# A change to a kernel

A Trainium2 kernel in Tile. Each change is traced through the code before it is run; then its result is given, and at the end why.

## The inputs

From the reference program:

~~~python
D_MODEL = 1024
BATCH = 1
SEQ = 256
DEPTH = 2
N_EVEN = (DEPTH + 1) // 2
N_ODD = DEPTH // 2
A_WIDTH = D_MODEL // 2
A_GROUP = 128
A_GROUPS = A_WIDTH // A_GROUP
A_CHUNK = 128
LN_EPS = 1e-5
B_WIDTH = D_MODEL // 2
B_HEAD = 64
B_HEADS = B_WIDTH // B_HEAD
LORA_W = 64
LORA_A = 64
LORA_G = 128
GN_EPS = 64e-5
SHIFT_W = 3 * B_WIDTH + LORA_W + LORA_A + LORA_G
EVEN_IN = 2 * A_WIDTH + SHIFT_W
C_HEAD = 64
C_HEADS = D_MODEL // C_HEAD
C_PATTERNS = ((128, 1), (512, 4), (2048, 16))
Q_BLOCK = 128
NEG_INF = -1e30
D_FF = 2816
CONV_WIDTH = 3
RMS_EPS = 1e-6
N_MIXERS = 2
N_HEADS = 8
HEAD_DIM = D_MODEL // N_HEADS
ATTN_WIDTH = N_HEADS * HEAD_DIM
BLOCK = 256
TOPK_BLOCKS = 3
QUERY_CHUNK = 32
D_FF_2 = int(math.ceil((8 * D_MODEL / 3) / 256) * 256)
N_ATTN_LAYERS = (DEPTH + 1) // 2
N_CONV_LAYERS = DEPTH // 2
EPS = 1e-6
_drawn_inputs = setup_inputs
def setup_inputs(seed=0):
    out = dict(first_inputs(seed))
    for name, value in second_inputs(seed + 1).items():
        if name != "x":
            out[name + "_2"] = value
    return out
def setup_inputs(seed=0):
    import zlib
    import numpy as np
    out = dict(_drawn_inputs(seed))
    spreads = {}
    factors = {'ev_ln_g': 6.084,
     'ev_ln_b': 5.54,
     'ev_b_s': 4.177,
     'ev_w2': 7.608,
     'ev_a0': 3.474,
     'ev_k_k': 8.0,
     'ev_k_a': 7.139,
     'ev_gn_g': 7.647,
     'ev_gn_b': 6.885,
     'od_norm': 8.0,
     'ff_norm': 3.044,
     'ff_conv_b': 3.024,
     'norm_mix_2': 4.675,
     'norm_ffn_2': 6.736,
     'q_gain_2': 8.0,
     'k_gain_2': 8.0}
    for name, (base, spread) in spreads.items():
        noise = np.random.default_rng([zlib.crc32(name.encode()), seed]).standard_normal(out[name].shape)
        drawn = base * np.exp(spread * noise) if base else spread * noise
        out[name] = __import__('jax').numpy.asarray(drawn.astype(out[name].dtype))
    for name, factor in factors.items():
        out[name] = (out[name] * factor).astype(out[name].dtype)
    return out
~~~

## The kernel

This version passes the check below. Parts that the changes do not touch are left out, as marked.

~~~python
import itertools
import math
from contextlib import ExitStack
from functools import partial
import concourse.bass as bass
import concourse.tile as tile
from concourse import mybir
from concourse._compat import with_exitstack
F32 = mybir.dt.float32
F32R = mybir.dt.float32r
AF = mybir.ActivationFunctionType
ALU = mybir.AluOpType
PSUM = bass.MemoryType.PSUM
D = 1024
T = 256
# ... lines 16 to 18 left out
UNIT = 1024
PER = 1
CHUNKS = 390
ADA_CHUNKS = 96
AHEAD = 4
# ... lines 24 to 32 stand in the diff
EV = 0
SOONI = 0
LAG = 3
AT = (2, 3)
XS = (1, 1, 2, 2, 2)
# ... lines 38 to 41 left out
GP = 0
# ... lines 43 to 51 left out
A = (16, 12, 40, 8)
AM = (8, 4, 8)
O = (20, 20, 18, 18)
COLS = [
    ("ev_norm", 8), ("ev_mu", 14), ("ev_a0", 4), ("ev_k_k", 4), ("ev_k_a", 4), ("ev_r_k", 4),
# ... lines 57 to 60 left out
NCOL = sum(n for _, n in COLS)
# ... lines 62 to 66 left out
BLK = 32
LEVELS = (32,)
DIAG = 128 * 128 + 128
CB = {n: i for i, n in enumerate(["ident", "bd64", "cols"])}
C0 = {n: i for i, n in enumerate(["tri", "nmask", "gate"] + [f"lv{s}" for s in LEVELS])}
class Kern:
# ... lines 73 to 97 left out
    def split_unit(self, pieces=1):
        nc, u = self.nc, self.nsplit
        c = u // PER
        while self.nchunk <= c:
            self.load_chunk()
        src = self.chunk_tiles[c][:, (u % PER) * UNIT:(u % PER + 1) * UNIT]
# ... lines 104 to 107 left out
        for i in range(pieces):
            w = slice(i * UNIT // pieces, (i + 1) * UNIT // pieces)
            self.split(hi[:, w], lo[:, w], src[:, w])
            yield
    def unit(self, u, ahead=4):
        total = CHUNKS * PER
        want = min(total, u + 1 + max(ahead + WSP - 5, 0))
        while self.nsplit < want:
            for _ in self.split_unit():
                pass
            while self.nchunk < CHUNKS and self.nchunk <= self.nsplit // PER + RAW - 1:
                self.load_chunk()
        return self.units.pop(u)
    def ada_setup(self):
# ... lines 122 to 124 left out
        nc.sync.dma_start(self.sc, self.ins["cvec"].to_broadcast([128, D]))
        self.sc_due = True
        self.mod = self.per.tile([128, 96], F32, tag="mod", name="mod")
    def ada_chunk(self):
# ... lines 129 to 136 left out
        for i in range(PER):
            f = a * PER + i
            w = t[:, i * UNIT:(i + 1) * UNIT]
            with self.soon(ADAP):
# ... lines 141 to 144 left out
    def ada_some(self, n, i, total):
        i = min(i, total - 1)
        for _ in range(n * (i + 1) // total - n * i // total):
            self.ada_chunk()
    def ada_part(self, layer, name):
        nc = self.nc
        i = 6 * layer + ["sh_m", "sc_m", "g_m", "sh_f", "sc_f", "g_f"].index(name)
        while self.nada < 8 * (i + 1):
            self.ada_chunk()
        m = self.per.tile([128, 8], F32, tag=f"{name}{layer}", name=f"{name}{layer}")
        nc.vector.tensor_tensor(out=m, in0=self.mod[:, 8 * i:8 * i + 8], in1=self.col("b_ada_2", 8 * i, 8), op=ALU.add)
        if name[:2] == "sc":
            g = self.col("norm_mix_2" if name[3] == "m" else "norm_ffn_2", 8 * layer, 8)
            nc.vector.scalar_tensor_tensor(out=m, in0=m, scalar=1.0, in1=g, op0=ALU.add, op1=ALU.mult)
        return m
    def col(self, name, i=0, n=1):
        o = COL[name] + i
        return self.cols[:, o:o + n]
    def const(self, name):
        return self.cb[:, CB[name] * 128:(CB[name] + 1) * 128]
    def soon(self, n=400):
        return self.tc.high_priority(offset=n)
# ... lines 167 to 170 left out
    def mm3(self, ps, whi, wlo, xhi, xlo, start, stop, sgc=False, keep=False):
        mm = self.nc.tensor.matmul
        kw = dict(skip_group_check=True) if sgc else {}
        first = mm(ps, whi, xhi, start=start, stop=False, **kw)
        if keep:
            self.tc.keep_in_program_order(first)
        mm(ps, whi, xlo, start=False, stop=False, **kw)
        mm(ps, wlo, xhi, start=False, stop=stop, **kw)
    def psum(self, name):
        return self.wk.tile([128, 512], F32, tag="wk", name=name)
    def psum_a(self, name):
        return self.ac.tile([128, 512], F32, tag="ac", name=name)
# ... lines 183 to 206 left out
    def norm_feed(self, st, f, x, first=False):
# ... lines 208 to 214 left out
    def square(self, st, f, x, first=False):
# ... lines 216 to 234 left out
        (nc.vector if first else nc.gpsimd).tensor_tensor(out=s, in0=st["a"], in1=sq, op=ALU.add)
        st["a"] = s
    def sums(self, ps, srcs, rhs, keep=False):
        mm = self.nc.tensor.matmul
# ... lines 239 to 248 left out
            self.nc.tensor.transpose(ps[:, hs], src[:, hs], self.const("ident"))
    def spread(self, ps, r, wide=None, keep=False):
# ... lines 251 to 254 left out
        for h in range(2):
            src = wide[:, h * 128:(h + 1) * 128] if n > 1 else r[:, h, 0:1].to_broadcast([128, 128])
            ins = self.nc.tensor.transpose(ps[:, h * 128:(h + 1) * 128], src, self.const("ident"))
            if keep:
                self.tc.keep_in_program_order(ins)
    def rsqrt(self, out, src, eps, name, scale=1.0):
# ... lines 261 to 265 left out
        nc.scalar.activation(sd, src, AF.Sqrt, bias=0.0 if eps is None else eps, scale=scale)
# ... lines 267 to 277 left out
    def norm_sums(self, st):
        nc, name = self.nc, st["name"]
        two = st["gain2"] is not None
        ps = st["ps"] = self.psum_a(f"ms_{name}")
        pv = ps[:, 256:260]
# ... lines 283 to 298 left out
        ps = st["ps"]
# ... lines 300 to 315 left out
        ps = self.psum(name)
# ... lines 317 to 333 left out
    def gemm_t(self, u, st, pv):
        mm = self.nc.tensor.matmul
# ... lines 336 to 349 left out
    def acc_unit(self, acc, f, w, xh, xl, first, last, keep=False):
        hi, lo = w
        self.mm3(acc[f // 2][:, (f % 2) * T:(f % 2 + 1) * T], hi[:, f * 128:(f + 1) * 128], lo[:, f * 128:(f + 1) * 128],
                 xh, xl, first and f % 2 == 0, last, sgc=True, keep=keep)
    def acc_all(self, acc, w, xh, xl, first, keep=False):
        for f in range(KT):
            self.acc_unit(acc, f, w, xh, xl, first, False, keep and f % 4 == 0)
    def acc_tail(self, acc, items, first, done, lag=LAG):
        n = len(items) - 1
        def one(f, i):
            w, xh, xl = items[i]
            self.acc_unit(acc, f, w, xh, xl, first and i == 0, i == n)
# ... lines 362 to 369 left out
    def residual(self, x, name, st, gate=None):
        nc = self.nc
        xn = x
        if gate is not None:
            gate = gate()
        def done(f, ps):
            if gate is None:
                nc.vector.tensor_tensor(out=xn[:, f, :], in0=ps, in1=x[:, f, :], op=ALU.add)
            else:
                nc.vector.scalar_tensor_tensor(out=xn[:, f, :], in0=ps, scalar=gate[:, f:f + 1], in1=x[:, f, :],
                                               op0=ALU.mult, op1=ALU.add)
            if st is not None:
# ... lines 382 to 385 left out
    def ffn(self, u0, st, x, name, nst, conv=None, gate=None, ada=0, over=18):
        nc = self.nc
        st_rs = st["rs"]
        with ExitStack() as es:
            fp = es.enter_context(self.tc.tile_pool(name=f"ffn{name}", bufs=2))
            if conv is not None:
                zb = [fp.tile([128, 2 + T], F32, tag=f"zb{i}", name=f"zb{i}_{name}", bufs=1) for i in range(6)]
# ... lines 393 to 406 left out
            def evac(kind, j, ps):
                nonlocal nz
                with self.soon(EV):
                    if conv is not None:
# ... lines 411 to 415 left out
                        t1 = fp.tile([128, T], F32, tag="t1", name=f"t1{kind}{j}_{name}")
                        nc.scalar.activation(t1, z[:, 2:], AF.Identity, scale=cw(2, tilei), bias=cb(tilei))
                        t2 = fp.tile([128, T], F32, tag="t2", name=f"t2{kind}{j}_{name}")
                        nc.vector.scalar_tensor_tensor(out=t2, in0=z[:, 1:1 + T], scalar=cw(1, tilei), in1=t1,
                                                       op0=ALU.mult, op1=ALU.add)
                        t3 = fp.tile([128, T], F32, tag="t3" + kind, name=f"t3{kind}{j}_{name}")
                        nc.vector.scalar_tensor_tensor(out=t3, in0=z[:, 0:T], scalar=cw(0, tilei), in1=t2,
                                                       op0=ALU.mult, op1=ALU.add)
                        if kind == "g":
                            s = fp.tile([128, T], F32, tag="s", name=f"s{j}_{name}")
                            nc.scalar.activation(s, t3, AF.Silu)
                            silu[j] = s
                        else:
                            g = fp.tile([128, T], F32, tag="g", name=f"g{j}_{name}")
                            nc.vector.tensor_tensor(out=g, in0=silu.pop(j), in1=t3, op=ALU.mult)
                    else:
                        z = fp.tile([128, T + 2], F32, tag="z" + kind, name=f"z{kind}{j}_{name}")
                        nc.vector.tensor_tensor(out=z, in0=ps[:, :T + 2], in1=st_rs, op=ALU.mult)
                        if kind == "g":
                            s = fp.tile([128, T], F32, tag="s", name=f"s{j}_{name}")
                            nc.scalar.activation(s, z[:, :T], AF.Silu, bias=z[:, T:T + 1])
                            silu[j] = s
                        else:
                            g = fp.tile([128, T], F32, tag="g", name=f"g{j}_{name}")
                            nc.vector.scalar_tensor_tensor(out=g, in0=z[:, :T], scalar=z[:, T:T + 1], in1=silu.pop(j),
                                                           op0=ALU.add, op1=ALU.mult)
                if kind == "v":
                    gh = fp.tile([128, T], F32R, tag="gh", name=f"gh{j}_{name}", bufs=4)
                    gl = fp.tile([128, T], F32R, tag="gl", name=f"gl{j}_{name}", bufs=4)
                    with self.soon(EV):
# ... lines 446 to 449 left out
            for i, (kind, j) in enumerate(order):
                u = u0 + i
                if kind in "gv":
                    ps = self.gemm_f(u, st, f"{kind}{j}_{name}")
# ... lines 454 to 459 left out
            xn, done = self.residual(x, name, nst() if nst else None, gate)
# ... lines 461 to 466 left out
    def mixer0(self, u0, st, x, nst):
        nc, tc = self.nc, self.tc
        mm = nc.tensor.matmul
        rs = st["rs"]
        ident = self.const("ident")
        with ExitStack() as es:
# ... lines 473 to 475 left out
            rep = lambda n: cst(n)[:, None, :].to_broadcast([128, 4, 128])
# ... lines 477 to 479 left out
            omu = mp.tile([128, 14], F32, tag="omu", name="omu")
            nc.vector.tensor_scalar(omu, self.col("ev_mu", 0, 14), -1.0, 1.0, op0=ALU.mult, op1=ALU.add)
            oka = mp.tile([128, 4], F32, tag="oka", name="oka")
            nc.vector.tensor_scalar(oka, self.col("ev_k_a", 0, 4), -1.0, 1.0, op0=ALU.mult, op1=ALU.add)
            zb = [mp.tile([128, 1 + T], F32, tag=f"zb{i}", name=f"zb0_{i}") for i in range(2)]
# ... lines 485 to 491 stand in the diff
            parts = {}
            Q = [dict(a=nc.scalar, s=nc.sync, p=nc.gpsimd)[c] for c in QS]
            dp = es.enter_context(tc.tile_pool(name="m0d", bufs=1, space=bass.MemoryType.DRAM))
            d1 = [dp.tile([4 * DIAG], F32, name=f"d1_{i}") for i in range(2)]
            d2 = [dp.tile([4 * DIAG], F32, name=f"d2_{i}") for i in range(2)]
            def full(d):
                return d[:].rearrange("(c r) -> c r", c=4)[:, :128 * 128].rearrange("c (p f) -> p c f", p=128)
            def diag(d):
                g = BLK * 128 + BLK
                return d[:].rearrange("(g r) -> g r", r=g)[:, :BLK * 128].rearrange("g (s t) -> g s t", s=BLK)[:, :, 0:BLK]
# ... lines 502 to 519 stand in the diff
                oh, ol = kb1(f"oh0_{k}", dt=F32R), kb1(f"ol0_{k}", dt=F32R)
                self.split(oh, ol, src)
                parts[k] = (oh, ol)
            ones1 = mp.tile([128, 128], F32, tag="ones1", name="ones1")
            nc.gpsimd.memset(ones1, 1.0)
# ... lines 525 to 531 left out
            def mixed_evac(ps, i, dst):
                z = zb[nz[0] % 2]
                nz[0] += 1
                with self.soon():
                    nc.vector.tensor_tensor(out=z[:, 1:], in0=ps[:, :T], in1=rs[:, :T], op=ALU.mult)
                    t = mp.tile([128, T], F32, tag="mt", name=f"mt1_{i}", bufs=2)
                    nc.scalar.mul(t, z[:, 1:], omu[:, i:i + 1])
# ... lines 539 to 545 stand in the diff
            nc.sync.dma_start(c0, self.ins["c0"])
            slg = mp.tile([128, T], F32, tag="slg", name="slg")
            mixed_tile(u + 1, 13, slg)
            nc.sync.dma_start(g2, self.ins["lora"][:, 1, :])
            u += 2
            nc.scalar.activation(slg, slg, AF.Sigmoid)
            nc.scalar.activation(lin[0:64, :], lin[0:64, :], AF.Tanh)
            sg = [mp.tile([128, 4, 128], F32, tag="T", name=f"sg{h}", bufs=4).rearrange("p a b -> p (a b)") for h in range(2)]
            for h in range(2):
                ps = self.psum_a(f"z{h}")
                mm(ps, lin[0:64, h * 128:(h + 1) * 128], lw[0:64, :], start=True, stop=True)
                nc.vector.tensor_tensor(out=sg[h], in0=ps, in1=w0b, op=ALU.add)
                nc.scalar.activation(sg[h], sg[h], AF.Sigmoid)
            av, pt, ipt = [], [], []
            for p in range(4):
                ps = self.psum_a(f"a{p}")
                mm(ps[:, :T], lw[64:128, p * 128:(p + 1) * 128], lin[64:128, :], start=True, stop=True)
                av.append(kb1(f"av{p}"))
                nc.scalar.activation(av[p], ps[:, :T], AF.Sigmoid, bias=self.col("ev_a0", p))
            pcs = mp.tile([128, 16], F32, tag="pcs", name="pcs")
            for p in range(4):
                ps = self.psum_a(f"L{p}")
                for h in range(2):
                    mm(ps[:, h * 128:(h + 1) * 128], sg[h][:, p * 128:(p + 1) * 128], cst("tri"), start=True, stop=True)
                lv = ps[:, :T].rearrange("p (c t) -> p c t", c=4)
                pt.append(kb1(f"pt{p}", (128, 4, 65)))
                ipt.append(kb1(f"ipt{p}", (128, 4, 64)))
                nc.gpsimd.memset(pt[p][:, :, 0:1], 1.0)
                nc.scalar.activation(pt[p][:, :, 1:65], lv, AF.Exp)
                nc.scalar.activation(ipt[p], lv, AF.Exp, scale=-1.0)
                nc.gpsimd.tensor_copy(pcs[:, p * 4:p * 4 + 4], pt[p][:, :, 64])
# ... lines 577 to 588 stand in the diff
            def quads(ps):
                return ps.rearrange("p (c t) -> p c t", c=4)
            def tok(dst, src, ps):
                for i in range(2):
                    nc.tensor.transpose(ps[:, i * 128:(i + 1) * 128], src[:, i * 128:(i + 1) * 128], ident)
                pv = ps[:, :T].rearrange("p (i f) -> p i f", i=2)
                dv = dst.rearrange("p (i c) f -> p i c f", c=2)
                for c, rc in enumerate(halves):
                    for h in halves:
# ... lines 598 to 611 stand in the diff
                self.flip(ps, kkr)
                rc = small(f"rc0{p}")
                sq = tmp(f"sq0{p}")
                for h in range(2):
                    for g, r in enumerate(halves):
                        nc.scalar.activation(sq[:, r], ps[:, h * 128 + 64 * g:h * 128 + 64 * g + 64], AF.Square,
                                             accum_out=rc[:, h, g:g + 1])
# ... lines 619 to 685 stand in the diff
                nc.gpsimd.tensor_scalar(bw, self.const("bd64"), self.col("ev_r_k", p), None, op0=ALU.mult)
# ... lines 687 to 692 stand in the diff
                nc.scalar.mul(g1, ps[:, :T], self.col("ev_gn_g", p))
                nc.vector.scalar_tensor_tensor(out=bv, in0=bv, scalar=self.col("ev_gn_b", p), in1=ps[:, :T], op0=ALU.add, op1=ALU.mult)
# ... lines 695 to 706 stand in the diff
                    Q[3].dma_start(tt, full(d2[i]))
                for s in LEVELS:
                    yield
                    ps = quads(pa(f"T{s}_{p}"))
                    for c in range(4):
                        nc.tensor.transpose(ps[:, c, :], tt[:, c, :], ident)
                    t = big(p, "T", 4)
                    nc.scalar.copy(t, ps)
                    yield
                    ps = quads(pa(f"Z{s}_{p}"))
                    for c in range(4):
                        mm(ps[:, c, :], mt[:, c, :], t[:, c, :], start=True, stop=True)
                    z = big(p, "T", 4)
                    nc.vector.tensor_tensor(out=z, in0=ps, in1=rep(f"lv{s}"), op=ALU.mult)
                    yield
                    ps = quads(pa(f"D{s}_{p}"))
                    for c in range(4):
# ... lines 724 to 730 stand in the diff
                for c in range(1, 4):
                    mm(pv[:, c, :], ta[:, c, :], tt[:, c, :], start=True, stop=True)
                wt = big(p, "T", 4)
                nc.scalar.copy(wt[:, 1:4, :], pv[:, 1:4, :])
                xs = None
                for c in range(4):
                    yield
                    ps = pa(f"sa{c}_{p}")
                    mm(ps[:, :128], tt[:, c, :], mv[:, c, :], start=True, stop=c == 0)
                    if c:
                        mm(ps[:, :128], wt[:, c, :], xs, start=False, stop=True)
                    sa = mp.tile([128, 128], F32, tag="sa", name=f"sa{c}_{p}", bufs=2)
                    nc.vector.tensor_copy(sa, ps[:, :128])
# ... lines 744 to 750 stand in the diff
                        if c:
                            nc.gpsimd.tensor_tensor(out=kvx, in0=kvx, in1=xs, op=ALU.add)
                        nc.vector.tensor_tensor(out=xn, in0=ps[:, :128], in1=kvx, op=ALU.add)
                        nc.vector.tensor_scalar(xn, xn, pc, None, op0=ALU.mult)
                    yield
                    ps = pa(f"o{c}_{p}")
                    if c:
                        mm(ps[:, :64], xs, ar[:, 1, c * 64:(c + 1) * 64], start=True, stop=False)
                    mm(ps[:, :64], sa, v["RB"][:, c, :], start=c == 0, stop=True)
                    oc = ot[:, c * 64:(c + 1) * 64]
                    nc.vector.tensor_tensor(out=oc, in0=ps[:, :64], in1=oc, op=ALU.add)
                    if c < 3:
                        xs = xn
                yield
                ps = pa(f"mn{p}")
                self.flip(ps, ot)
                tv = ps[:, :T].rearrange("p (g v) -> p g v", v=64)
                on = tmp(f"on{p}")
                mv = mp.tile([128, 4, 2], F32, tag="ba4", name=f"ba4{p}", bufs=2)
                for g in range(4):
                    bs = mp.tile([128, 6], F32, tag="bs", name=f"bs{g}{p}", bufs=2)
                    nc.vector.bn_stats(bs, tv[:, g, :])
                    nc.vector.bn_aggr(mv[:, g, :], bs)
                yield
                rc = small(f"rc1{p}")
                self.rsqrt(rc.rearrange("p a b -> p (a b)"), mv[:, :, 1], self.epsg, f"gn{p}")
                for g in range(4):
                    nc.vector.tensor_scalar(on[:, 64 * g:64 * g + 64], tv[:, g, :], mv[:, g, 0:1], rc[:, g // 2, g % 2:g % 2 + 1],
                                            op0=ALU.subtract, op1=ALU.mult)
                yield
                self.flip(ps[:, T:], on)
                nc.vector.tensor_tensor(out=ot, in0=ps[:, T:], in1=v["g1"], op=ALU.mult)
                nc.vector.tensor_tensor(out=ot, in0=ot, in1=bv, op=ALU.add)
                part(4 + p, ot)
            u += 12
            def gating(u):
                bsb = mp.tile([128, 512], F32, tag="bsb", name="bsb")
                nc.sync.dma_start(bsb, self.ins["rows"][1:2, :].to_broadcast([128, 512]))
                wsm = mp.tile([128, 4, 128], F32, tag="w0b", name="wsm")
                nc.sync.dma_start(wsm, self.ins["wsT"])
                nc.gpsimd.tensor_tensor(out=wsm, in0=wsm, in1=rep("gate"), op=ALU.mult)
                rsc = st["rc"][:, :, 0]
                pv = [self.psum(f"gv{h}") for h in range(2)]
                yield from self.gemm_t(u, st, pv)
                u += 4
                vn = []
                for h in range(2):
                    v = mp.tile([128, 512], F32, tag="lw", name=f"vt{h}", bufs=2)
                    nc.scalar.mul(v, pv[h], rsc[:, h:h + 1])
# ... lines 800 to 808 left out
                mm(ps, ones1, wsm.rearrange("p g t -> p (g t)"), start=True, stop=True)
                for g in range(4):
                    gs = slice(g * 128, (g + 1) * 128)
                    nc.vector.scalar_tensor_tensor(out=bsb[:, gs], in0=ps[:, gs], scalar=self.col("ev_ln_b", g), in1=bsb[:, gs],
                                                   op0=ALU.mult, op1=ALU.add)
                for g in range(4):
                    ps = self.gemm_f(u + g, st, f"u{g}")
                    uz = mp.tile([128, T], F32, tag="mt", name=f"uz{g}", bufs=2)
                    nc.vector.tensor_tensor(out=uz, in0=ps[:, :T], in1=rs[:, :T], op=ALU.mult)
                    ps = self.psum(f"mx{g}")
                    for h in range(2):
                        mm(ps[:, h * 128:(h + 1) * 128], vn[h][:, g * 128:(g + 1) * 128], wsm[:, g, :], start=True, stop=True)
                    mx = mp.tile([128, T], F32, tag="mt", name=f"mx{g}", bufs=2)
                    nc.vector.scalar_tensor_tensor(out=mx.rearrange("p (h t) -> p h t", h=2),
                                                   in0=ps[:, :T].rearrange("p (h t) -> p h t", h=2), scalar=self.col("ev_ln_g", g),
                                                   in1=bsb[:, None, g * 128:(g + 1) * 128].to_broadcast([128, 2, 128]),
                                                   op0=ALU.mult, op1=ALU.add)
                    nc.vector.tensor_tensor(out=mx, in0=mx, in1=uz, op=ALU.mult)
                    part(g, mx)
                    yield
            def together(*gs):
                gs = [iter(g) for g in gs]
                while gs:
                    gs = [g for g in gs if next(g, gs) is not gs]
                    yield
            def run(main, fill, every, skip):
                for i, _ in enumerate(main):
                    if i >= skip and (i - skip) % every == 0:
                        next(fill, None)
            def rest(g):
                for _ in g:
                    pass
            def low(g, n):
                while True:
                    with self.soon(n):
                        if next(g, g) is g:
                            return
                    yield
            gate = low(gating(u), GP)
            u += 8
            acc = None
            def out_begin():
                nonlocal acc
                acc = self.acc_begin("m0")
                for k in range(6):
                    self.acc_all(acc, self.unit(u + k, AHEAD if k < 3 else 6 - k), *parts[k], k == 0, k >= KEEP)
# ... lines 855 to 876 stand in the diff
            run(second, fill, *EVERY[1])
            rest(fill)
            tail = [(self.unit(u + 6 + k, 4 - k), *parts[6 + k]) for k in range(2)]
            xn, done = self.residual(x, "m0", nst())
            self.acc_tail(acc, tail, False, done)
# ... lines 882 to 886 left out
    def softmax(self, mp, ps, bias, name, bufs, scale=None):
# ... lines 888 to 892 left out
        with self.soon():
            for i, sl in enumerate(rows):
                nc.vector.tensor_tensor_reduce(out=s[:, sl], in0=ps[:, sl], in1=bias[:, sl], scale=1.0, scalar=-3e38,
                                               op0=ALU.add, op1=ALU.max, accum_out=mx[:, i:i + 1])
            if scale is None:
# ... lines 898 to 900 left out
            for i, sl in enumerate(rows):
                nc.scalar.activation(s[:, sl], s[:, sl], AF.Exp, bias=mx[:, i:i + 1],
                                     scale=1.0 if scale is None else scale[:, i:i + 1], accum_out=sm[:, i:i + 1])
            nc.vector.reciprocal(sm, sm)
            for i, sl in enumerate(rows):
                nc.vector.tensor_scalar(s[:, sl], s[:, sl], sm[:, i:i + 1], None, op0=ALU.mult)
        yield
        pt = self.psum_a(f"pt_{name}")
        for b in range(3):
            nc.tensor.transpose(pt[:, b * 128:(b + 1) * 128], s[:, b * 128:(b + 1) * 128], self.const("ident"))
        pts = mp.tile([128, 384], F32, tag="pts", name=f"pts_{name}", bufs=bufs)
        with self.soon():
            nc.scalar.copy(pts, pt[:, :384])
        yield pts
    def mixer1(self, u0, st, x, nst):
        nc, tc = self.nc, self.tc
        mm = nc.tensor.matmul
        rs = st["rs"]
        with ExitStack() as es:
# ... lines 920 to 927 left out
            def evac(i, ps):
                with self.soon():
# ... lines 930 to 936 left out
            def scores():
                for i in range(8):
                    pp = [self.psum_a(f"s1_{2 * i + h}") for h in range(2)]
                    for o, q, k in ((0, 0, 128), (128, 128, 256)):
                        for h in range(2):
                            r = slice(64 * h, 64 * h + 64)
                            mm(pp[h][:, o:o + k], qs[r, i, q:q + 128], ks[r, i, 0:k], start=True, stop=True)
                    for h in range(2):
                        yield self.softmax(mp, pp[h], bias, f"1_{2 * i + h}", 16)
            sc = scores()
            wait = []
            npt = itertools.count()
            def step(more=True):
                n = next(sc, None) if more else None
                if n is not None:
                    next(n)
                    wait.append(n)
                if wait and (len(wait) > WL1 or n is None):
                    pts[next(npt)] = next(wait.pop(0))
            for i in range(8):
                ps = self.gemm_f(u + i, st, f"q1_{i}")
                with self.soon():
# ... lines 959 to 964 left out
            def pv_pair(i):
                po = self.psum(f"o1_{i}")
                pf = [pts.pop(2 * i + h) for h in range(2)]
                for kb, q, k in ((0, slice(0, 256), slice(0, 256)), (1, slice(128, 256), slice(256, 384))):
                    for h in range(2):
                        r = slice(64 * h, 64 * h + 64)
                        mm(po[r, q], vz[:, kb, 2 * i + h, :], pf[h][:, k], start=kb == 0, stop=kb == 1, skip_group_check=True)
                oh = mp.tile([128, T], F32R, tag="oh", name=f"oh1_{i}", bufs=8)
                ol = mp.tile([128, T], F32R, tag="ol", name=f"ol1_{i}", bufs=8)
                with self.soon():
                    self.split(oh, ol, po[:, :T])
                part[i] = (oh, ol)
            for half in range(2):
                pv = [self.psum(f"v1_{half}{h}") for h in range(2)]
                for q, _ in enumerate(self.gemm_t(u, st, pv)):
# ... lines 980 to 984 left out
                for h in range(2):
                    with self.soon():
                        nc.scalar.mul(vz[:, h, half * 8:half * 8 + 8, :], pv[h].rearrange("p (a d) -> p a d", d=64), rsc[:, h:h + 1])
            while wait:
# ... lines 989 to 999 left out
    def mixer2(self, u0, st, x, nst, gate):
        nc, tc = self.nc, self.tc
        mm = nc.tensor.matmul
        rs = st["rs"]
        with ExitStack() as es:
# ... lines 1005 to 1024 left out
                    nc.tensor.transpose(ps[:, h * 128:(h + 1) * 128], src[:, h * 128:(h + 1) * 128], self.const("ident"))
# ... lines 1026 to 1062 left out
            def step():
# ... lines 1064 to 1067 left out
                if wait and (len(wait) > WL or n is None):
                    pts[next(npt)] = next(wait.pop(0))
# ... lines 1070 to 1109 left out
            while wait:
# ... lines 1111 to 1188 left out
    def main(self):
# ... lines 1190 to 1210 left out
        first = self.split_unit(4)
# ... lines 1212 to 1239 left out
        x, u, st = stage(x, self.mixer2, u, st, lambda: nb("f2", part(0, "sc_f"), part(0, "sh_f")),
                         gate=lambda: part(0, "g_m"))
        x, u, st = stage(x, self.ffn, u, st, lambda: nb("m3", part(1, "sc_m"), part(1, "sh_m")), name="f2",
                         gate=lambda: part(0, "g_f"), ada=A[2], over=O[2])
        x, u, st = stage(x, self.mixer3, u, st, lambda: nb("f3", part(1, "sc_f"), part(1, "sh_f")),
                         gate=lambda: part(1, "g_m"))
# ... lines 1246 to 1269 left out
def _pack(inputs):
# ... lines 1271 to 1282 left out
    wv = g["od_w_qkv"][0][:, 2048:]
# ... lines 1284 to 1352 left out
~~~

## The check

Each version is built for the chip and then run in the instruction-level simulator with its race detector on. The run must end, and the outputs must be finite and agree with the reference within bounds. A version can fail by a data race, a semaphore race, a deadlock, NaN or inf, wrong values, a read of memory that it has not written, or a refusal by the build. The simulator fills memory that was never written with NaN and refuses most reads of bytes that still belong to an earlier tile. Tile gives a tile its slot at its first write; tiles of one tag take their slots in the order in which the code first writes them, while other ready work may be reordered; a deadlock over slots is found when the kernel is built.

## Change 1, to the kernel above

~~~diff
--- before.py
+++ after.py
@@ -24,9 +24,8 @@
 RAW = 3
 WSP = 4
 EVERY = ((2, 1), (1, 18))
-START = 2
-START2 = 0
-INVE = "vv"
+H = (1, 0, 1, 0)
+IS = 3
 KEEP = 2
 QS = "aaaa"
 ADAP = -300
@@ -485,7 +484,7 @@
             for z in zb:
                 nc.gpsimd.memset(z[:, 0:1], 0.0)
             bd = {}
-            for n in ("B", "K", "MK", "V", "MT0", "MT1", "A0", "A1", "MT2", "MT3"):
+            for n in ("B", "K", "MK", "V", "MT0", "MT1", "A", "MT2", "MT3"):
                 bd[n] = mp.tile([128, 4, 128], F32, tag="bd" + n, name="bd" + n)
                 tc.keep_in_program_order(nc.gpsimd.memset(bd[n], 0.0))
             nz = [0]
@@ -502,18 +501,17 @@
             NB = 1024 // BLK
             xi = mp.tile([2 * NB, BLK, BLK], F32, tag="xi", name="xi")
             iw = mp.tile([2 * NB, BLK * BLK // 4], F32, tag="iw", name="iw")
-            def invert(b):
-                x = xi[b * NB:(b + 1) * NB]
-                w = iw[b * NB:(b + 1) * NB]
-                e = dict(v=nc.vector, p=nc.gpsimd)[INVE[b]]
-                e.memset(x.rearrange("p s t -> p (s t)")[:, 0:BLK * BLK:BLK + 1], 1.0)
+            def invert():
+                nc.vector.memset(xi.rearrange("p s t -> p (s t)")[:, 0:BLK * BLK:BLK + 1], 1.0)
                 for j in range(BLK - 2, 0, -1):
                     n = BLK - 1 - j
-                    wv = w[:, :j * n].rearrange("p (s t) -> p s t", s=j)
+                    w = iw[:, :j * n].rearrange("p (s t) -> p s t", s=j)
                     with self.soon(SOONI):
-                        e.tensor_tensor(out=wv, in0=x[:, :j, j:j + 1].to_broadcast([NB, j, n]),
-                                        in1=x[:, j:j + 1, j + 1:].to_broadcast([NB, j, n]), op=ALU.mult)
-                        e.tensor_tensor(out=x[:, :j, j + 1:], in0=x[:, :j, j + 1:], in1=wv, op=ALU.add)
+                        nc.vector.tensor_tensor(out=w, in0=xi[:, :j, j:j + 1].to_broadcast([2 * NB, j, n]),
+                                                in1=xi[:, j:j + 1, j + 1:].to_broadcast([2 * NB, j, n]), op=ALU.mult)
+                        nc.vector.tensor_tensor(out=xi[:, :j, j + 1:], in0=xi[:, :j, j + 1:], in1=w, op=ALU.add)
+                    if j % IS == 1:
+                        yield
             def kb1(name, shape=(128, T), dt=F32):
                 return mp.tile(list(shape), dt, tag="kb1", name=name, bufs=12)
             def part(k, src):
@@ -539,7 +537,7 @@
                     nc.vector.scalar_tensor_tensor(out=dst, in0=z[:, 0:T], scalar=self.col("ev_mu", i), in1=t,
                                                    op0=ALU.mult, op1=ALU.add)
             u = u0
-            lin = mp.tile([128, T], F32, tag="kp", name="lin", bufs=2)
+            lin = mp.tile([128, T], F32, tag="kp", name="lin", bufs=4)
             mixed_tile(u, 12, lin)
             nc.sync.dma_start(lw, self.ins["lora"][:, 0, :])
             nc.sync.dma_start(w0b, self.ins["rows"][0:1, :].to_broadcast([128, 512]))
@@ -577,12 +575,6 @@
             def c64(ap):
                 return ap.rearrange("p (c t) -> p c t", c=4)
             halves = [slice(0, 64), slice(64, 128)]
-            hook = [None]
-            def between():
-                if hook[0] is not None:
-                    g, hook[0] = hook[0], None
-                    next(g, None)
-                    hook[0] = g
             S = [{} for _ in range(4)]
             def big(p, tag, bufs=2):
                 return mp.tile([128, 4, 128], F32, tag=tag, name=f"{tag}_{p}_{self.uid()}", bufs=bufs)
@@ -598,14 +590,14 @@
                         nc.scalar.copy(dv[h, :, c, h], pv[rc, :, h])
             def mixed(p):
                 v = S[p]
-                for n, (tag, i, bufs) in enumerate((("kp", 4 + p, 2), ("rp", p, 3), ("vp", 8 + p, 3))):
+                for n, (tag, i, bufs) in enumerate((("kp", 4 + p, 4), ("rp", p, 4), ("vp", 8 + p, 4))):
                     v[tag] = mp.tile([128, T], F32, tag=tag, name=f"{tag}{p}", bufs=bufs)
                     mixed_tile(u0 + 2 + 3 * p + n, i, v[tag])
                     yield
-            def phase1(p):
+            def front(p):
                 v = S[p]
                 pa = self.psum_a
-                kp, rp, vp = v["kp"], v["rp"], v["vp"]
+                kp, rp = v["kp"], v["rp"]
                 kkr = tmp(f"kkr{p}")
                 nc.scalar.mul(kkr, kp, self.col("ev_k_k", p))
                 ps = pa(f"ss{p}")
@@ -619,67 +611,76 @@
                 wide = tmp(f"rw0{p}")
                 nc.vector.tensor_scalar(rc, rc, 1e-24, None, op0=ALU.max)
                 self.rsqrt(rc, rc, None, f"kk{p}")
+                yield
                 ps = ps[:, T:]
                 self.spread(ps, rc, wide)
                 nkk = tmp(f"nkk{p}")
                 nc.vector.scalar_tensor_tensor(out=nkk, in0=kkr, scalar=-1.0, in1=ps[:, :T], op0=ALU.mult, op1=ALU.mult)
                 kka = tmp(f"kka{p}")
                 nc.vector.scalar_tensor_tensor(out=kka, in0=nkk, scalar=-1.0, in1=av[p], op0=ALU.mult, op1=ALU.mult)
-                k2 = mp.tile([128, T], F32, tag="k2", name=f"k2{p}", bufs=2)
-                nc.vector.tensor_scalar(k2, av[p], self.col("ev_k_a", p), oka[:, p:p + 1], op0=ALU.mult, op1=ALU.add)
-                nc.vector.tensor_tensor(out=k2, in0=k2, in1=kp, op=ALU.mult)
                 ar = v["ar"] = mp.tile([128, 2, T], F32, tag="ar", name=f"ar{p}", bufs=4)
                 nc.vector.tensor_tensor(out=c64(ar[:, 0, :]), in0=c64(nkk), in1=pt[p][:, :, 0:64], op=ALU.mult)
                 nc.vector.tensor_tensor(out=c64(ar[:, 1, :]), in0=c64(rp), in1=pt[p][:, :, 1:65], op=ALU.mult)
-                yield
-                for n, src in (("B", kka), ("K", k2)):
-                    for r in halves:
-                        nc.vector.tensor_tensor(out=bd[n][r, :, r], in0=c64(src)[r], in1=ipt[p][r], op=ALU.mult)
-                between()
-                mt = v["mt"] = bd[f"MT{p}"]
-                rk = {}
-                for n, m, o in (("B", mt, "RB"), ("K", bd["MK"], "RK")):
-                    ps = pa(f"n{n}{p}")
-                    pv = quads(ps)
-                    for c in range(4):
-                        mm(pv[:, c, :].rearrange("p (a t) -> p a t", a=2), bd[n][:, c, :], ar[:, :, c * 64:(c + 1) * 64],
-                           start=True, stop=True)
-                    for r in halves:
-                        nc.vector.tensor_tensor(out=m[r, :, r], in0=pv[r, :, 0:64], in1=rep("nmask")[r, :, 0:64], op=ALU.mult)
-                    if n == "B":
-                        b, i = divmod(p, 2)
-                        with self.soon():
-                            Q[0].dma_start(full(d1[i]), mt)
-                            Q[1].dma_start(xi[p * NB // 2:(p + 1) * NB // 2], diag(d1[i]))
-                    rk[o] = mp.tile([128, 4, 64], F32, tag=o, name=f"{o}{p}", bufs=4 if o == "RB" else 1)
-                    nc.vector.tensor_tensor(out=rk[o], in0=pv[:, :, 64:128], in1=rep("nmask")[:, :, 64:128], op=ALU.mult)
-                    between()
-                v["RB"] = rk["RB"]
+                for r in halves:
+                    nc.vector.tensor_tensor(out=bd["B"][r, :, r], in0=c64(kka)[r], in1=ipt[p][r], op=ALU.mult)
+                yield
+                chunk(p, "B", bd[f"MT{p}"], "RB", 4)
+                with self.soon():
+                    Q[0].dma_start(full(d1[p % 2]), bd[f"MT{p}"])
+                    Q[1].dma_start(xi[p * NB // 2:(p + 1) * NB // 2], diag(d1[p % 2]))
+                yield
+                pv = quads(pa(f"tB{p}"))
+                for c in range(4):
+                    nc.tensor.transpose(pv[:, c, :], bd["B"][:, c, :], ident)
+                v["trB"] = big(p, "trB", 4)
+                nc.scalar.copy(v["trB"], pv)
+                nc.vector.tensor_scalar(av[p], av[p], self.col("ev_k_a", p), oka[:, p:p + 1], op0=ALU.mult, op1=ALU.add)
+                nc.vector.tensor_tensor(out=kp, in0=av[p], in1=kp, op=ALU.mult)
+                yield
+            def chunk(p, n, m, o, bufs):
+                v = S[p]
+                pv = quads(self.psum_a(f"n{n}{p}"))
+                for c in range(4):
+                    mm(pv[:, c, :].rearrange("p (a t) -> p a t", a=2), bd[n][:, c, :], v["ar"][:, :, c * 64:(c + 1) * 64],
+                       start=True, stop=True)
+                for r in halves:
+                    nc.vector.tensor_tensor(out=m[r, :, r], in0=pv[r, :, 0:64], in1=rep("nmask")[r, :, 0:64], op=ALU.mult)
+                v[o] = mp.tile([128, 4, 64], F32, tag=o, name=f"{o}{p}", bufs=bufs)
+                nc.vector.tensor_tensor(out=v[o], in0=pv[:, :, 64:128], in1=rep("nmask")[:, :, 64:128], op=ALU.mult)
+            def back(p):
+                v = S[p]
+                pa = self.psum_a
+                k2, rp, vp = v["kp"], v["rp"], v["vp"]
+                for r in halves:
+                    nc.vector.tensor_tensor(out=bd["K"][r, :, r], in0=c64(k2)[r], in1=ipt[p][r], op=ALU.mult)
+                yield
+                chunk(p, "K", bd["MK"], "RK", 1)
+                yield
                 tok(bd["V"], vp, pa(f"tV{p}"))
-                tr = v["tr"] = {}
-                for n in ("B", "K"):
-                    pv = quads(pa(f"t{n}{p}"))
-                    for c in range(4):
-                        nc.tensor.transpose(pv[:, c, :], bd[n][:, c, :], ident)
-                    tr[n] = big(p, "trB", 4) if n == "B" else big(p, "T", 4)
-                    nc.scalar.copy(tr[n], pv)
-                between()
+                pv = quads(pa(f"tK{p}"))
+                for c in range(4):
+                    nc.tensor.transpose(pv[:, c, :], bd["K"][:, c, :], ident)
+                tr = big(p, "T", 4)
+                nc.scalar.copy(tr, pv)
+                yield
                 pv = quads(pa(f"MV{p}"))
                 for c in range(4):
                     mm(pv[:, c, :], bd["MK"][:, c, :], bd["V"][:, c, :], start=True, stop=True)
                 mv = v["mv"] = big(p, "MV", 4)
                 nc.scalar.copy(mv, pv)
+                yield
                 pv = quads(pa(f"KV{p}"))
                 for c in range(3):
-                    mm(pv[:, c, :], tr["K"][:, c, :], bd["V"][:, c, :], start=True, stop=True)
+                    mm(pv[:, c, :], tr[:, c, :], bd["V"][:, c, :], start=True, stop=True)
                 kv = v["kv"] = mp.tile([128, 3, 128], F32, tag="KV", name=f"KV{p}", bufs=4)
                 nc.scalar.copy(kv, pv[:, 0:3, :])
-                between()
+                yield
                 pv = quads(pa(f"OV{p}")[:, :T])
                 for c in range(4):
-                    mm(pv[:, c, :], bd["V"][:, c, :], rk["RK"][:, c, :], start=True, stop=True)
+                    mm(pv[:, c, :], bd["V"][:, c, :], v["RK"][:, c, :], start=True, stop=True)
                 ot = v["ot"] = mp.tile([128, T], F32, tag="ot", name=f"ot{p}", bufs=4)
                 nc.scalar.copy(c64(ot), pv)
+                yield
                 bv = v["bv"] = mp.tile([128, T], F32, tag="bv", name=f"bv{p}", bufs=4)
                 nc.vector.tensor_tensor(out=bv, in0=rp, in1=k2, op=ALU.mult)
                 bw = mp.tile([128, 128], F32, tag="bw", name=f"bw{p}", bufs=1)
@@ -687,6 +688,7 @@
                 ps = pa(f"bo{p}")
                 mm(ps[:, :T], bw, bv, start=True, stop=True)
                 nc.vector.tensor_tensor(out=bv, in0=ps[:, :T], in1=vp, op=ALU.mult)
+                yield
                 ps = pa(f"gg{p}")
                 mm(ps[:, :T], g2[:, p * 128:(p + 1) * 128], slg, start=True, stop=True)
                 g1 = v["g1"] = kb1(f"g1{p}")
@@ -695,12 +697,10 @@
                 yield
             def phase2(p):
                 v = S[p]
-                b, i = divmod(p, 2)
+                i = p % 2
                 pa = self.psum_a if p < 2 else self.psum
-                mt, ar, tr, mv, kv, ot, bv = (v[n] for n in ("mt", "ar", "tr", "mv", "kv", "ot", "bv"))
-                if i:
-                    invert(b)
-                yield
+                ar, mv, kv, ot, bv = (v[n] for n in ("ar", "mv", "kv", "ot", "bv"))
+                mt, trb = bd[f"MT{p}"], v["trB"]
                 tt = big(p, "TT", 3)
                 with self.soon():
                     Q[2].dma_start(diag(d2[i]), xi[p * NB // 2:(p + 1) * NB // 2])
@@ -724,7 +724,7 @@
                         mm(ps[:, c, :], z[:, c, :], tt[:, c, :], start=True, stop=True)
                     nc.vector.tensor_tensor(out=tt, in0=ps, in1=tt, op=ALU.add)
                     if s == LEVELS[0]:
-                        ta = bd[f"A{i}"]
+                        ta = bd["A"]
                         tok(ta, ar[:, 0, :], pa(f"tA{p}"))
                 yield
                 pv = quads(pa(f"W{p}"))
@@ -744,7 +744,7 @@
                     yield
                     if c < 3:
                         ps = pa(f"xs{c}_{p}")
-                        mm(ps[:, :128], tr["B"][:, c, :], sa, start=True, stop=True)
+                        mm(ps[:, :128], trb[:, c, :], sa, start=True, stop=True)
                         xn = mp.tile([128, 128], F32, tag="xs", name=f"xs{c}_{p}", bufs=4)
                         pc = pcs[:, p * 4 + c:p * 4 + c + 1]
                         kvx = kv[:, c, :]
@@ -855,22 +855,20 @@
                     yield
             chain = itertools.chain
             for d in d2:
-                nc.gpsimd.dma_start(full(d), bd["A1"])
+                nc.gpsimd.dma_start(full(d), bd["A"])
             rest(mixed(0))
             rest(mixed(1))
-            hook[0] = fill = chain(mixed(2), mixed(3))
-            rest(together(phase1(0), phase1(1)))
-            rest(fill)
+            def mix(*gs):
+                gs = [(iter(g), n) for g, n in gs if n]
+                while gs:
+                    gs = [(g, n) for g, n in gs if sum(next(g, gs) is not gs for _ in range(n)) == n]
+                    yield
+            rest(mix((together(front(0), front(1)), 1), (chain(mixed(2), mixed(3)), H[0])))
+            rest(mix((together(front(2), front(3)), 1), (gate, H[1])))
+            inverse = invert()
+            rest(mix((chain(together(back(0), back(1)), together(back(2), back(3))), 1), (inverse, H[2]), (gate, H[3])))
             first = together(phase2(0), phase2(1))
-            for _ in range(START):
-                next(first)
-            hook[0] = itertools.islice(gate, 4)
-            for _ in together(phase1(2), phase1(3)):
-                pass
-            hook[0] = None
             second = together(phase2(2), phase2(3))
-            for _ in range(START2):
-                next(second)
             run(first, gate, *EVERY[0])
             rest(gate)
             fill = low(out_begin(), FP)
~~~

### Trace

**Step 1. The hunks.**
1. Constants: `START`, `START2` and `INVE` go. `H = (1, 0, 1, 0)` and `IS = 3` come.
2. `bd`: `A0` and `A1` become one `A`. Like the others it is a single [128, 4, 128] tile, zeroed once.
3. `invert` covers all 64 partitions of `xi`/`iw` on `nc.vector`, as a generator that yields when `j % 3 == 1`.
4. `lin`: tag `kp`, `bufs=4`.
5. `between` and `hook` go.
6. `mixed`: `kp`, `rp` and `vp` all get 4 slots.
7. `phase1` splits into `front`, `chunk` and `back`, with new yields. `k2` is now computed in place in `kp`, with `av[p]` scaled in place. `trB`, `RB` and `RK` are kept in `S[p]`.
8. `phase2`: no inversion, `ta = bd["A"]`, `trb`.
9. Driver: `mix` rounds, all fronts, then all backs with the inverse, then `phase2`.

**Step 2. The driver and `mix`.** Entries with `n == 0` are dropped, so `H[1]` and `H[3]` remove `gate` from two calls. Each round takes `n` steps and drops a generator that ends. `invert` yields at j = 28, 25, ..., 1, which is 10 yields. `back` has 8 yields, so two `together` pairs give more than 11 rounds. Either way `rest` drains everything, so the inverse is fully traced before `phase2(0)`. `gate` is drained later by `run(first, gate, ...)` and `rest(gate)`. No generator is lost.

**Step 3. `invert` over 64 partitions.** NB = 1024 // 32 = 32, so `xi` has 64 partitions and p covers 16p to 16p+15. The four loads `Q[1].dma_start(xi[...], diag(d1[p % 2]))` stand in the fronts, all traced before `invert()`. The diagonal memset follows the loads. At j = 30, n = 1, `w` is [64, 30, 1]. At j = 16, n = 15, it is 240 elements. At j = 1, n = 30. The maximum j·n is 240, and `iw` holds 256. All operands start at partition 0, so the two SBUF inputs share a quadrant, which the Trainium skill asks of a VectorE instruction. This closes.

**Step 4. Space and slots.** `kp` +2, `rp` +1 and `vp` +1 slots of 1 KiB make +4096 bytes per partition. `k2` loses 2048 and one `A` tile loses 2048. The net is 0. `kp` has five tiles (lin and kp0 to kp3) on four slots; kp3 waits for `lin`, whose readers are traced earlier. `g1` takes `kb1` slots that the `av` and `pt` tiles free after the fronts. The slot counts behind `tmp`, `small` and the `ac` pool are left out.

**Step 5. `RK` with one slot.** `bufs` is 1, and `chunk(1, "K")` writes RK1 before OV0, the reader of RK0, is traced. Can this lock? OV0 needs `bd["V"]` and RK0. `bd["V"]` comes from `vp` through transposes and copies, none of which needs RK1. The RK1 write on Vector can be placed after OV0, while nK1 holds one PSUM slot. The printed lines show no cycle, though the `ac` slot count is not visible.

**Step 6. `bd["B"]` across the new yield.** The front writes

`nc.vector.tensor_tensor(out=bd["B"][r, :, r], in0=c64(kka)[r], in1=ipt[p][r], op=ALU.mult)`

then yields, and only then calls `chunk(p, "B", bd[f"MT{p}"], "RB", 4)`, whose matmul reads `bd[n][:, c, :]`. Does another front write between? `together` is

`gs = [g for g in gs if next(g, gs) is not gs]`

which steps every generator once per round. By hand for `together(front(0), front(1))`:
- round 1: both stop after the `rsqrt`;
- round 2: front(0) writes `bd["B"]` from kka0 and stops; front(1) writes the same blocks from kka1 and stops;
- round 3: front(0) computes MT0 and RB0 from `bd["B"]`, which now holds p = 1; front(1) does so for p = 1;
- round 4: `trB` of p = 0 is transposed from p = 1's data too.

There is one `bd["B"]` tile, and it is allocated once, so no slot rotation separates them. Tile keeps the traced order write 0, write 1, read 0, so there is no race, only the wrong operand. The removed `phase1` had its yield before the B writes and none until after the last use of the `bd` tiles. The second pair, front(2) and front(3), repeats this for p = 2. This is a fault on every schedule.

**Step 7. The same question for `back`.** `bd["K"]` is written, then a yield, then `chunk(p, "K", bd["MK"], "RK", 1)`. back(1) overwrites K before chunk 0 reads it. `bd["MK"]` is then rewritten by chunk 1 before `MV0`, and `bd["V"]` by back(1)'s `tok` before `MV0`, `KV0` and `OV0`. So mv, kv and ot of p = 0 and p = 2 all carry p = 1's and p = 3's data.

**Step 8. `bd["A"]` in `phase2`.** `tok(ta, ar[:, 0, :], ...)` is followed by a yield and then `mm(pv[:, c, :], ta[:, c, :], tt[:, c, :], ...)`. phase2(0) and phase2(1) run in step, so W0 reads A of p = 1. The former `bd[f"A{i}"]` kept the pair apart. The fill of `d2` from `bd["A"]` is traced before any `tok`, so it still copies zeros.

**Step 9. Finite or not.** The off-diagonal zeros of the `bd` tiles are kept, because the writes cover only the diagonal blocks, so no unwritten memory is read. MT0 pairs `pt` of p = 0 with `ipt` of p = 1, so the decays no longer cancel, and the triangular inverse could grow. The decay inputs are not printed, so overflow is possible but not shown. The later normalisation makes the output finite if the inverse is.

**Step 10. In-place `kp` and `av`.** `kp` is last read as k by the scaled copy into `kkr`, and `av[p]` by kka, both traced before the in-place writes. Order is kept, and `back` reads `kp` as k2 afterwards.

**Step 11. Weighing.** The shared `bd` tiles overwritten across yields are certain. Half the head pairs use another pair's B, K, V and A, and the mixer feeds the residual. Wrong finite values are forecast. Overflow to inf from mismatched decays is the next possibility, and a slot deadlock over the unseen counts comes after it.

Verdict before the run: it gives wrong values (chance of passing: 2 in 100).

### Result

The version produced NaN or inf.

~~~text
NonfiniteError: iw_190 has 15 nonfinite elements, 0.09765625%
~~~

## Trying a fix

Steps 6 to 8 found it; step 9 gives its overflow. `iw_190` is the product scratch: 15 of 15360 elements is 0.09765625%, or 64 partitions by 240, the size at j = 16 and 15. Each shared tile's writes and reads must share one step; a second set would cost space.

~~~diff
--- before.py
+++ after.py
@@ -624,10 +624,8 @@
                 for r in halves:
                     nc.vector.tensor_tensor(out=bd["B"][r, :, r], in0=c64(kka)[r], in1=ipt[p][r], op=ALU.mult)
-                yield
                 chunk(p, "B", bd[f"MT{p}"], "RB", 4)
                 with self.soon():
                     Q[0].dma_start(full(d1[p % 2]), bd[f"MT{p}"])
                     Q[1].dma_start(xi[p * NB // 2:(p + 1) * NB // 2], diag(d1[p % 2]))
-                yield
                 pv = quads(pa(f"tB{p}"))
                 for c in range(4):
@@ -654,7 +652,5 @@
                 for r in halves:
                     nc.vector.tensor_tensor(out=bd["K"][r, :, r], in0=c64(k2)[r], in1=ipt[p][r], op=ALU.mult)
-                yield
                 chunk(p, "K", bd["MK"], "RK", 1)
-                yield
                 tok(bd["V"], vp, pa(f"tV{p}"))
                 pv = quads(pa(f"tK{p}"))
@@ -663,5 +659,4 @@
                 tr = big(p, "T", 4)
                 nc.scalar.copy(tr, pv)
-                yield
                 pv = quads(pa(f"MV{p}"))
                 for c in range(4):
@@ -669,5 +664,4 @@
                 mv = v["mv"] = big(p, "MV", 4)
                 nc.scalar.copy(mv, pv)
-                yield
                 pv = quads(pa(f"KV{p}"))
                 for c in range(3):
@@ -675,5 +669,4 @@
                 kv = v["kv"] = mp.tile([128, 3, 128], F32, tag="KV", name=f"KV{p}", bufs=4)
                 nc.scalar.copy(kv, pv[:, 0:3, :])
-                yield
                 pv = quads(pa(f"OV{p}")[:, :T])
                 for c in range(4):
@@ -725,7 +718,7 @@
                     nc.vector.tensor_tensor(out=tt, in0=ps, in1=tt, op=ALU.add)
                     if s == LEVELS[0]:
+                        yield
                         ta = bd["A"]
                         tok(ta, ar[:, 0, :], pa(f"tA{p}"))
-                yield
                 pv = quads(pa(f"W{p}"))
                 for c in range(1, 4):
~~~

Each pair now writes and fully reads `B`, then `K`, `MK`, `V` and `RK`, and later `A`, within one step, so its partner cannot intervene. No tile or byte is added, and `phase2` keeps its round count. Fewer rounds in `front` and `back` shift the interleaving with `mixed` and `invert`; both still drain. The remaining risk is a slot cycle over left-out counts, or a second fault behind the overflow, and both look small. Chance of passing: 88 in 100.

The patched version passed the check.

The run confirms that no printed tile clash, slot cycle or second fault remains for the check; the patched version was not run on a chip. The patch cures the fault: each set of writes is read before the partner's turn. It gives up finer interleaving, with `front` at 2 yields instead of 4 and `back` at 3 instead of 8. Only the `B` fault of step 6 reaches `xi` and `iw`, through `MT`; the faults of steps 7 and 8 feed neither, so the message does not report them. No hunk was tested alone.

## Why change 1 failed

The rule is that a tile allocated once holds only its last traced write, and Tile keeps that order without asking which pair a value belongs to. So a generator that `together` steps beside its partner may not yield between a shared tile's write and its last read if the partner writes the same bytes in that gap. In the earlier passing kernel `phase1` had no yield of its own there; `between()` advanced only the hook, and `bd[f"A{i}"]` served `phase2`.

Tile keeps the traced order, so a chip would compute with the same wrong operand: harm (not run).

The trace in hindsight. Step 6 found the cause correctly. Step 9 left open how it shows, and step 11 ranked that wrongly. Step 9 says "overflow is possible but not shown" and that "The later normalisation makes the output finite if the inverse is", then the forecast assumed a finite inverse. That last quoted sentence is also too strong: the swapped `K` meets the other pair's decays in `MK` and `RK`, outside the inverse, and a normalisation does not make an infinite value finite. The check also counts nonfinite values on the way.

The printed code pointed toward overflow: `nc.scalar.activation(ipt[p], lv, AF.Exp, scale=-1.0)` gives a factor exp(-L) that can grow large unless the matching `pt` cancels it, and `in0=xi[:, :j, j:j + 1]` times row j compounds entries that are already accumulated. The inputs list also scales `ev_w2` by 7.608. The exact size depends on `tri` and the drawn values, which are not printed.

Step 7's K, MK and V fault and step 8's A fault are real by the same reading. The patched version has neither: `back` no longer yields from the K writes until after `OV`, and `tok(ta, ...)` stands with its reader, no yield between. Step 5's no-cycle finding agrees with the build completing.

To carry over. When generators that share one tile gain a yield between its write and its read, step them round by round; if the operand swapped in is exp(-L) meant to cancel exp(L), follow the magnitudes through the recurrence before forecasting finite values.
